# A change to a kernel

A Trainium2 kernel in Tile. Each change is traced through the code before it is run; then its result is given, and at the end why.

## The inputs

From the reference program:

~~~python
D_MODEL = 1024
BATCH = 1
SEQ = 512
DEPTH = 2
HEAD_DIM = 64
HEADS_A = 8
VDIM_A = 2 * HEAD_DIM
WIDTH_A = HEADS_A * VDIM_A
DILATED_GROUPS = ((128, 1), (512, 4), (2048, 16))
N_GROUPS_B = 3
HEADS_PER_GROUP_B = 4
HEADS_B = N_GROUPS_B * HEADS_PER_GROUP_B
WIDTH_B = HEADS_PER_GROUP_B * HEAD_DIM
D_FF = 4 * D_MODEL
ROPE_THETA = 500000.0
ROT_FRACTION = 4
Q_BLOCK = 128
EPS = 1e-6
NEG_INF = -1e30
Q_A_COLS = HEADS_A * 2 * HEAD_DIM
K_A_COLS = HEADS_A * 2 * HEAD_DIM
V_A_COLS = HEADS_A * VDIM_A
QKV_B_COLS = HEADS_B * HEAD_DIM
GATE_COLS = 2 * D_MODEL
IN_COLS = Q_A_COLS + K_A_COLS + V_A_COLS + 3 * QKV_B_COLS + GATE_COLS
IN_SPLITS = (
    Q_A_COLS,
    Q_A_COLS + K_A_COLS,
    Q_A_COLS + K_A_COLS + V_A_COLS,
    Q_A_COLS + K_A_COLS + V_A_COLS + QKV_B_COLS,
    Q_A_COLS + K_A_COLS + V_A_COLS + 2 * QKV_B_COLS,
    Q_A_COLS + K_A_COLS + V_A_COLS + 3 * QKV_B_COLS,
)
kernel_name = "hybrid_diffattn_dilated_encoder"
def setup_inputs(seed: int = 0) -> dict:
    key = jax.random.key(seed)
    ks = jax.random.split(key, 20)
    D = D_MODEL
    nrm = lambda k, shape, s: jax.random.normal(k, shape, jnp.float32) * s
    x = nrm(ks[0], (BATCH, SEQ, D), 1.0)
    c = nrm(ks[1], (BATCH, D), 1.0)
    offsets = jax.random.randint(ks[2], (BATCH, 1), 0, 1024, dtype=jnp.int32)
    positions = (jnp.arange(SEQ, dtype=jnp.int32)[None, :] + offsets).astype(jnp.int32)
    return {
        "x": x,
        "c": c,
        "positions": positions,
        "ada_w": nrm(ks[3], (DEPTH, D, 6 * D), D ** -0.5),
        "ada_b": nrm(ks[4], (DEPTH, 6 * D), 0.02),
        "norm_mix_g": 1.0 + nrm(ks[5], (DEPTH, D), 0.02),
        "norm_mlp_g": 1.0 + nrm(ks[6], (DEPTH, D), 0.02),
        "w_in": nrm(ks[7], (DEPTH, D, IN_COLS), D ** -0.5),
        "qk_gain_a": 1.0 + nrm(ks[8], (DEPTH, 2, HEAD_DIM), 0.02),
        "lambda_a": nrm(ks[9], (DEPTH, 4, HEAD_DIM), 0.1),
        "subln_g_a": 1.0 + nrm(ks[10], (DEPTH, VDIM_A), 0.02),
        "qk_gain_b": 1.0 + nrm(ks[11], (DEPTH, 2, HEAD_DIM), 0.02),
        "w_branch_a": nrm(ks[12], (DEPTH, WIDTH_A, D), WIDTH_A ** -0.5),
        "w_branch_b": nrm(ks[13], (DEPTH, WIDTH_B, D), WIDTH_B ** -0.5),
        "gate_bias": nrm(ks[14], (DEPTH, GATE_COLS), 0.02),
        "w_out": nrm(ks[15], (DEPTH, D, D), D ** -0.5),
        "w_mlp_up": nrm(ks[16], (DEPTH, D, D_FF), D ** -0.5),
        "w_mlp_down": nrm(ks[17], (DEPTH, D_FF, D), D_FF ** -0.5),
    }
def setup_inputs(seed=0):
    import zlib
    import numpy as np
    out = dict(_drawn_inputs(seed))
    spreads = {}
    factors = {'norm_mix_g': 8.0,
     'norm_mlp_g': 2.74,
     'qk_gain_a': 8.0,
     'lambda_a': 8.0,
     'subln_g_a': 8.0,
     'qk_gain_b': 8.0,
     'gate_bias': 8.0}
    for name, (base, spread) in spreads.items():
        noise = np.random.default_rng([zlib.crc32(name.encode()), seed]).standard_normal(out[name].shape)
        drawn = base * np.exp(spread * noise) if base else spread * noise
        out[name] = __import__('jax').numpy.asarray(drawn.astype(out[name].dtype))
    for name, factor in factors.items():
        out[name] = (out[name] * factor).astype(out[name].dtype)
    return out
~~~

## The kernel

This version passes the check below.

~~~python
import math
from contextlib import ExitStack
import numpy as np
import concourse.bass as bass
import concourse.tile as tile
from concourse import mybir
from concourse._compat import with_exitstack
F32 = mybir.dt.float32
R32 = mybir.dt.float32r
BF = mybir.dt.bfloat16
I32 = mybir.dt.int32
AF = mybir.ActivationFunctionType
OP = mybir.AluOpType
AX = mybir.AxisListType
DEPTH = 2
D = 1024
NT = 4
KT = 8
HEADS = 8
NFF = 32
FCH = 4
EPS = 1e-6
NEG = -1e30
ROT = 16
THETA = 500000.0
NB_Q = 14
def _pi_parts():
    two_pi = 2.0 * math.pi
    c1 = round(two_pi * 2.0 ** 8) / 2.0 ** 8
    c2 = round((two_pi - c1) * 2.0 ** 19) / 2.0 ** 19
    c3 = two_pi - c1 - c2
    return c1, c2, c3
@with_exitstack
def trunk(ctx, tc, x, c, pos, ada_w, ada_b, g_mix, g_mlp, w_qkv, w_gate, gain_a, gain_b, lam_a,
          subln, w_ba, w_bb, gate_b, w_out, w_up, w_down, out):
    nc = tc.nc
    pool = lambda name, bufs=1, space=bass.MemoryType.SB: ctx.enter_context(
        tc.tile_pool(name=name, bufs=bufs, space=space))
    PS = bass.MemoryType.PSUM
    consts = pool("consts")
    smallp = pool("small", 24)
    bigp = pool("big", 24)
    rawp = pool("raw", 4)
    wp = pool("w", 5)
    halfp = pool("half", 10)
    pp = pool("p", 2)
    sp = pool("scr", 2)
    accp = pool("acc", 2, PS)
    ssp = pool("ss", 3, PS)
    tpp = pool("tp", 2, PS)
    pvp = pool("pv", 1, PS)
    dram = pool("dram", 1, bass.MemoryType.DRAM)
    def nosync(after, before):
        tc.add_manual_dep(after.ins, before.ins.name,
                          mybir.DependencyInfo(mybir.DependencyClass.NoSync,
                                               mybir.DependencyReason.DATA), reason="order")
    small = lambda shape, name: smallp.tile(shape, F32, name=name, tag="s")
    ordered = {"on": False}
    class Ordered:
        def __init__(self, eng):
            self.eng, self.last = eng, None
        def __getattr__(self, name):
            f = getattr(self.eng, name)
            def call(*a, **k):
                ins = f(*a, **k)
                if ordered["on"] and self.last is not None:
                    nosync(ins, self.last)
                self.last = ins
                return ins
            return call
    T_, V_, S_, G_ = Ordered(nc.tensor), Ordered(nc.vector), Ordered(nc.scalar), Ordered(nc.gpsimd)
    matmul = T_.matmul
    transpose = T_.transpose
    big = lambda shape, dt, name: bigp.tile(shape, dt, name=name, tag="big")
    turns = [0]
    def acc(wide=True):
        turns[0] += 1
        if wide and turns[0] % 5 >= 2:
            return ssp.tile([128, 512], F32, name="acc", tag="s")
        return accp.tile([128, 512], F32, name="acc", tag="acc")
    tps = lambda: tpp.tile([128, 4, 128], F32, name="tp", tag="tp")
    cbc = consts.tile([128, D], F32, name="cbc")
    nc.sync.dma_start(cbc, bass.AP(tensor=c.tensor, offset=c.offset, ap=[[0, 128], [1, D]]))
    ii = sp.tile([128, 128], F32, name="ii", tag="sq")
    G_.iota(ii, pattern=[[-1, 128]], base=0, channel_multiplier=1,
                   allow_small_or_imprecise_dtypes=True)
    identr = consts.tile([128, 128], R32, name="identr")
    V_.tensor_scalar(identr, ii, 0.0, None, op0=OP.is_equal)
    ident = identr.bitcast(F32)
    half_neg = consts.tile([128, 8], F32, name="half_neg")
    V_.memset(half_neg, -0.5)
    xr = {}
    def load_x(t, src):
        xt = big([128, D], F32, "xt")
        nc.sync.dma_start(xt, src[t])
        return xt
    modT, nscale, nlam, sg, gb = {}, {}, {}, {}, {}
    for l in range(DEPTH):
        modT[l] = consts.tile([128, 48], F32, name=f"modT{l}")
    silu_i = [S_.activation(cbc, cbc, AF.Silu)]
    adab = {}
    for l in range(DEPTH):
        adab[l] = consts.tile([128, 48], F32, name=f"adab{l}")
        nc.sync.dma_start(adab[l], ada_b[l])
    def ada(l, j):
        raw = rawp.tile([128, D], F32, name="raw", tag="raw")
        nc.sync.dma_start(raw, ada_w[l, j])
        V_.tensor_tensor_reduce(raw, raw, cbc, 1.0, adab[l][:, j:j + 1], OP.mult, OP.add,
                                       modT[l][:, j:j + 1])
    gnorm = {}
    for l in range(DEPTH):
        for m, src in ((0, g_mix), (1, g_mlp)):
            gnorm[l, m] = consts.tile([128, KT], F32, name=f"gn{l}{m}")
            nc.sync.dma_start(gnorm[l, m], src[l])
    post = consts.tile([128, NT], I32, name="post")
    nc.sync.dma_start(post, pos)
    lamt, gaint = {}, {}
    for l in range(DEPTH):
        lamt[l] = sp.tile([128, 4, 64], F32, name="lamt", tag="y")
        nc.sync.dma_start(lamt[l], bass.AP(tensor=lam_a.tensor, offset=lam_a.offset + l * 256,
                                           ap=[[0, 128], [1, 256]]))
        gaint[l] = consts.tile([128, 2, 2, 64], F32, name=f"gain{l}")
        for i, g in enumerate((gain_a, gain_b)):
            nc.sync.dma_start(gaint[l][:, i], bass.AP(tensor=g.tensor, offset=g.offset + l * 128,
                                                      ap=[[0, 128], [1, 128]]))
        sg[l] = consts.tile([128, 1], F32, name=f"sg{l}")
        nc.sync.dma_start(sg[l], subln[l])
        gb[l] = consts.tile([128, 16], F32, name=f"gb{l}")
        nc.sync.dma_start(gb[l], gate_b[l])
    lam_init = {l: 0.8 - 0.6 * math.exp(-0.3 * l) for l in range(DEPTH)}
    for l in range(DEPTH):
        d2 = small([128, 2], "d2")
        lj = sp.tile([128, 2, 64], F32, name="lj", tag="sq")
        lv = lamt[l].rearrange("p (a b) d -> p a b d", b=2)
        V_.tensor_mul(lj, lv[:, :, 0], lv[:, :, 1])
        V_.reduce_sum(d2, lj, axis=AX.X)
        e2 = small([128, 2], "e2")
        silu_i.append(S_.activation(e2, d2, AF.Exp))
        nlam[l] = consts.tile([128, 1], F32, name=f"nlam{l}")
        V_.tensor_sub(nlam[l], e2[:, 1:2], e2[:, 0:1])
        V_.tensor_scalar(nlam[l], nlam[l], -lam_init[l], None, op0=OP.add)
        V_.tensor_scalar(sg[l], sg[l], 1.0 - lam_init[l], None, op0=OP.mult)
    posf = consts.tile([128, NT], F32, name="posf")
    V_.tensor_copy(posf, post)
    inv_freq = (THETA ** (-np.arange(0, ROT, 2) / ROT)).astype(np.float32)
    ang = consts.tile([128, NT, 8], F32, name="ang")
    for i in range(8):
        V_.tensor_scalar(ang[:, :, i], posf, float(inv_freq[i]), None, op0=OP.mult)
    magic = 1.5 * 2.0 ** 23
    kt3 = sp.tile([128, 3, NT, 8], F32, name="kt3", tag="y")
    kk, ka, kb = kt3[:, 0], kt3[:, 1], kt3[:, 2]
    V_.tensor_scalar(kk, ang, 1.0 / (2.0 * math.pi), magic, op0=OP.mult, op1=OP.add)
    V_.tensor_scalar(kk, kk, -magic, None, op0=OP.add)
    V_.tensor_scalar(ka, kk, 1.0 / 2048.0, magic, op0=OP.mult, op1=OP.add)
    V_.tensor_scalar(ka, ka, -magic, 2048.0, op0=OP.add, op1=OP.mult)
    V_.tensor_sub(kb, kk, ka)
    for cp in _pi_parts():
        for kx in (ka, kb):
            V_.scalar_tensor_tensor(ang, kx, -float(cp), ang, op0=OP.mult, op1=OP.add)
    lim = 3.1415925
    V_.tensor_scalar(ang, ang, lim, -lim, op0=OP.min, op1=OP.max)
    sn = consts.tile([128, NT, 8], F32, name="sn")
    cs = consts.tile([128, NT, 8], F32, name="cs")
    silu_i.append(S_.activation(sn, ang, AF.Sin))
    V_.scalar_tensor_tensor(kk, ang, -1.0, ang, op0=OP.mult, op1=OP.min)
    V_.tensor_scalar(kk, kk, math.pi / 2.0, None, op0=OP.add)
    silu_i.append(S_.activation(cs, kk, AF.Sin))
    nsn = consts.tile([128, NT, 8], F32, name="nsn")
    V_.tensor_scalar(nsn, sn, -1.0, None, op0=OP.mult)
    GT = consts.tile([128, NT, 4, 64], F32, name="GT")
    ST = consts.tile([128, NT, 2, 4, 16], F32, name="ST")
    def tables(l):
        g = gaint[l]
        G_.tensor_scalar(g[:, :, 0], g[:, :, 0], 0.125, None, op0=OP.mult)
        g4 = g.rearrange("p a b d -> p (a b) d")
        G_.tensor_copy(GT, g4[:, None].to_broadcast([128, NT, 4, 64]))
        for hf in range(2):
            G_.tensor_mul(
                GT[:, :, :, 8 * hf:8 * hf + 8],
                g4[:, None, :, 8 * hf:8 * hf + 8].to_broadcast([128, NT, 4, 8]),
                cs[:, :, None].to_broadcast([128, NT, 4, 8]))
            for ab in range(2):
                for qk in range(2):
                    G_.tensor_mul(
                        ST[:, :, ab, 2 * qk:2 * qk + 2, 8 * hf:8 * hf + 8],
                        g[:, ab, qk, 8 - 8 * hf:16 - 8 * hf][:, None, None].to_broadcast([128, NT, 2, 8]),
                        (nsn, sn)[hf][:, :, None].to_broadcast([128, NT, 2, 8]))
    mask0 = consts.tile([128, 7, 128], BF, name="mask0")
    mask12 = consts.tile([128, 2, 128], BF, name="mask12")
    def masks():
        ii = sp.tile([128, 128], F32, name="ii", tag="sq")
        G_.iota(ii, pattern=[[-1, 128]], base=0, channel_multiplier=1,
                       allow_small_or_imprecise_dtypes=True)
        mf = pp.tile([128, 7, 128], F32, name="mf", tag="p")
        G_.iota(mf, pattern=[[-1, 7], [-4, 128]], base=3, channel_multiplier=4,
                       allow_small_or_imprecise_dtypes=True)
        V_.scalar_tensor_tensor(mf, mf, -1.0, mf, op0=OP.mult, op1=OP.max)
        V_.tensor_scalar(mask0, mf, 64.0, NEG, op0=OP.is_gt, op1=OP.mult)
        V_.scalar_tensor_tensor(mf[:, 0], ii, -1.0, ii, op0=OP.mult, op1=OP.max)
        V_.tensor_scalar(mask12[:, 0], mf[:, 0], 64.0, NEG, op0=OP.is_gt, op1=OP.mult)
        V_.tensor_scalar(mf[:, 1], ii, 0.25, magic, op0=OP.mult, op1=OP.add)
        V_.tensor_scalar(mf[:, 1], mf[:, 1], -magic, -4.0, op0=OP.add, op1=OP.mult)
        V_.tensor_add(mf[:, 1], mf[:, 1], ii)
        V_.tensor_scalar(mf[:, 1], mf[:, 1], 0.0, -1.0, op0=OP.is_equal, op1=OP.add)
        V_.tensor_scalar(mask12[:, 1], mf[:, 1], -NEG, None, op0=OP.mult)
    def split_w(src, n=1024, scale=None, eng=None):
        raw = rawp.tile([128, 1024], F32, name="raw", tag="raw")
        nc.sync.dma_start(raw[:, :n], src)
        hi = wp.tile([128, 1024], R32, name="wh", tag="wh")
        lo = wp.tile([128, 1024], R32, name="wl", tag="wl")
        if scale is None:
            S_.activation(hi[:, :n], raw[:, :n], AF.Copy)
            (eng or V_).tensor_sub(lo[:, :n], raw[:, :n], hi[:, :n].bitcast(F32))
        else:
            S_.activation(hi[:, :n], raw[:, :n], AF.Copy, scale=scale)
            V_.scalar_tensor_tensor(lo[:, :n], raw[:, :n], scale, hi[:, :n].bitcast(F32),
                                           op0=OP.mult, op1=OP.subtract)
        return hi, lo
    def mm3(o, sh, sl, mh, ml, start, stop):
        matmul(o, sh, mh, start=start, stop=False)
        matmul(o, sh, ml, start=False, stop=False)
        matmul(o, sl, mh, start=False, stop=stop)
    def rsq(o, a, n):
        G_.tensor_scalar(a, a, EPS, None, op0=OP.add)
        G_.tensor_tensor(o, a, half_neg[:, :n], op=OP.pow)
    def norm(l, m, t, xt, aT, hT):
        n = pp.tile([128, D], F32, name="n", tag="p")
        ms = small([128, 1], "ms")
        rs = small([128, 1], "rs")
        S_.activation(n, xt, AF.Square, scale=1.0 / 32.0, accum_out=ms)
        rsq(rs, ms, 1)
        S_.activation(n, xt, AF.Copy, scale=rs)
        bT = modT[l][:, 24 * m:24 * m + 8]
        for q in range(2):
            tp = tps()
            for k in range(4):
                transpose(tp[:, k], n[:, (4 * q + k) * 128:(4 * q + k + 1) * 128], ident)
            h32 = sp.tile([128, 4, 128], F32, name="h32", tag="f512", bufs=6)
            for k in range(4):
                kt = 4 * q + k
                cols = slice(128 * t, 128 * t + 128)
                V_.tensor_scalar(h32[:, k], tp[:, k], aT[:, kt:kt + 1], bT[:, kt:kt + 1],
                                        op0=OP.mult, op1=OP.add)
                S_.activation(hT[kt][:, 0, cols], h32[:, k], AF.Copy)
                V_.tensor_sub(hT[kt][:, 1, cols], h32[:, k], hT[kt][:, 0, cols].bitcast(F32))
    def affine(l, m):
        aT = small([128, KT], "aT")
        sc = modT[l][:, 24 * m + 8:24 * m + 16]
        V_.scalar_tensor_tensor(aT, sc, 1.0, gnorm[l, m], op0=OP.add, op1=OP.mult)
        return aT
    def grow(l, m):
        g = pp.tile([128, D], F32, name="grow", tag="p")
        for q in range(2):
            tp = tps()
            for k in range(4):
                j = 24 * m + 16 + 4 * q + k
                transpose(tp[:, k], modT[l][:, j:j + 1].to_broadcast([128, 128]), ident)
            S_.activation(g[:, 512 * q:512 * q + 512], tp.rearrange("p a b -> p (a b)"), AF.Copy)
        return g
    def qkv(l, p, ab, hT):
        w, kv = [], []
        def load(i):
            w.append(split_w(w_qkv[l, p, i], 768))
        def begin():
            kv.extend([big([128, 2, 512], R32, "q2"), big([128, 2, 512], R32, "k2"),
                       halfp.tile([128, 512], R32, name="kl", tag="half"),
                       halfp.tile([128, NT, 128], F32, name="v", tag="half")])
        def slot(t):
            st = {}
            tk = slice(128 * t, 128 * t + 128)
            def part(k0, k1, f=None):
                if k0 == 0:
                    if t == 0:
                        begin()
                    st["ps"] = acc(False)
                for kt in range(k0, k1):
                    wh, wl = w[kt // 2]
                    cw = slice(384 * (kt % 2), 384 * (kt % 2) + 384)
                    mm3(st["ps"][:, :384], hT[kt][:, 0, tk], hT[kt][:, 1, tk], wh[:, cw], wl[:, cw],
                        kt == 0, kt == KT - 1)
                if k1 == KT and f is not None:
                    f(st["ps"][:, 384:512])
            def post1():
                ps, v = st["ps"], kv[3]
                ps4 = ps[:, :256].rearrange("p (a d) -> p a d", d=64)
                sq = sp.tile([128, 4, 64], F32, name="sq", tag="sq")
                S_.activation(sq, ps4, AF.Square, scale=0.125)
                S_.activation(v[:, t], ps[:, 256:384], AF.Copy)
                ms = small([128, 4], "ms4")
                rs = small([128, 4], "rs4")
                V_.reduce_sum(ms, sq, axis=AX.X)
                rsq(rs, ms, 4)
                y = st["y"] = sp.tile([128, 4, 64], F32, name="y", tag="y")
                g = GT[:, t, 2 * ab:2 * ab + 2][:, :, None].to_broadcast([128, 2, 2, 64])
                V_.tensor_mul(y.rearrange("p (a b) d -> p a b d", b=2),
                              ps4.rearrange("p (a b) d -> p a b d", b=2), g)
                sw = sp.tile([128, 4, 2, 8], F32, name="sw")
                V_.tensor_mul(sw, ps4[:, :, :16].rearrange("p a (h d) -> p a h d", h=2)[:, :, ::-1],
                              ST[:, t, ab].rearrange("p a (h d) -> p a h d", h=2))
                G_.tensor_add(y[:, :, :16], y[:, :, :16], sw.rearrange("p a h d -> p a (h d)"))
                G_.tensor_mul(y, y, rs[:, :, None].to_broadcast([128, 4, 64]))
            def post2():
                y = st["y"]
                T = sp.tile([128, 12, 64], R32, name="T", tag="T", bufs=3)
                S_.activation(T[:, 0:10:3], y, AF.Copy)
                V_.tensor_copy(T[:, 5:9:3], y[:, 2:4])
                V_.tensor_sub(T[:, 1:3], y[:, 0:2], T[:, 0:4:3].bitcast(F32))
                V_.tensor_sub(T[:, 10:12], y[:, 2:4], T[:, 6:10:3].bitcast(F32))
                st["T"] = T.rearrange("p a d -> p (a d)")
            def turn():
                q2, k2, kl, _ = kv
                T = st["T"]
                tp = tps()
                for i, a in enumerate((0, 128, 320, 512)):
                    transpose(tp[:, i].bitcast(R32), T[:, a:a + 128], identr)
                S_.activation(q2[:, :, tk], tp[:, 0:2], AF.Copy)
                S_.activation(k2[:, :, tk], tp[:, 2:4], AF.Copy)
            def turn_kl(o):
                transpose(o.bitcast(R32), st["T"][:, 640:768], identr)
                V_.tensor_copy(kv[2][:, tk], o)
            return {"parts": [lambda f: part(0, 3), lambda f: part(3, 6), lambda f: part(6, 8, f)],
                    "turn": turn, "kl": turn_kl, "post1": post1, "post2": post2}
        return {"kv": kv, "load": load, "slots": [slot(t) for t in range(NT)]}
    last_exp = [None]
    def scores(o, c, qt, kv, ks):
        q2, k2, kl, _ = kv
        matmul(o, q2[:, c, qt], k2[:, c, ks], start=True, stop=False)
        r = slice(64 * c, 64 * c + 64)
        matmul(o, q2[r, c, qt], kl[r, ks], start=False, stop=True)
    def to_T(src, dst):
        tp = tps()
        for t in range(NT):
            transpose(tp[:, t], src[:, t], ident)
        tpf = tp.rearrange("p a b -> p (a b)")
        S_.activation(dst[:, 0], tpf, AF.Copy)
        V_.tensor_sub(dst[:, 1], tpf, dst[:, 0].bitcast(F32))
    def att_a(l, kv, oaT):
        st = {}
        def begin():
            st["pv"] = pvp.tile([128, NT, 128], F32, name="pv", tag="pv")
            st["r"] = small([128, NT, 2], "r0")
        def tile_(t):
            u = {}
            qt = slice(128 * t, 128 * t + 128)
            def score():
                if t == 0:
                    begin()
                nm = small([128, 2], "nm")
                p = u["p"] = pp.tile([128, 2, 512], F32, name="p", tag="p")
                sm = u["sm"] = small([128, 2], "sm")
                ss = [ssp.tile([128, 512], F32, name="s", tag="s") for _ in range(2)]
                for cc in range(2):
                    scores(ss[cc], cc, qt, kv, slice(0, 512))
                    V_.reduce_max(nm[:, cc:cc + 1], ss[cc], axis=AX.X, negate=True)
                    last_exp[0] = S_.activation(p[:, cc], ss[cc], AF.Exp, bias=nm[:, cc:cc + 1],
                                                accum_out=sm[:, cc:cc + 1])
            def mix():
                p, sm, r2 = u["p"], u["sm"], st["r"][:, t]
                V_.reciprocal(r2, sm)
                rho = small([128, 1], "rho")
                V_.scalar_tensor_tensor(rho, sm[:, 0:1], nlam[l], r2[:, 1:2], op0=OP.mult, op1=OP.mult)
                V_.scalar_tensor_tensor(p[:, 0], p[:, 1], rho, p[:, 0], op0=OP.mult, op1=OP.add)
            def turn():
                tp = tps()
                for k in range(4):
                    transpose(tp[:, k], u["p"][:, 0, 128 * k:128 * k + 128], ident)
                u["wT"] = sp.tile([128, 4, 128], F32, name="wT", tag="f512", bufs=6)
                S_.activation(u["wT"], tp, AF.Copy)
            def value():
                for k in range(4):
                    matmul(st["pv"][:, t], u["wT"][:, k], kv[3][:, k], start=k == 0, stop=k == 3)
            def leave():
                pv = st["pv"]
                if t == 0:
                    st["so"] = small([128, NT], "so")
                    st["o"] = sp.tile([128, NT, 128], F32, name="o", tag="f512", bufs=6)
                o = st["o"]
                S_.activation(o[:, t], pv[:, t], AF.Square, scale=st["r"][:, t, 0:1],
                              accum_out=st["so"][:, t:t + 1])
                S_.activation(o[:, t], pv[:, t], AF.Copy)
                if t == NT - 1:
                    after()
            return {"score": (0, score), "mix": (0, mix), "turn": (2, turn), "value": (2, value),
                    "leave": (3, leave)} | ({"out": (4, lambda: to_T(st["o"], oaT))} if t == NT - 1 else {})
        def after():
            r0, so, o = st["r"][:, :, 0], st["so"], st["o"]
            G_.tensor_scalar(so, so, 1.0 / 128.0, EPS, op0=OP.mult, op1=OP.add)
            f = small([128, NT], "f")
            G_.tensor_tensor(f, so, half_neg[:, :NT], op=OP.pow)
            G_.tensor_mul(f, f, r0)
            G_.tensor_mul(o, o, f[:, :, None].to_broadcast([128, NT, 128]))
        return [tile_(t) for t in range(NT)]
    def att_b(kvs, obT):
        st = {}
        def begin():
            st["pv"] = pvp.tile([128, NT, 2, 64], F32, name="pvb", tag="pv")
            st["sum"] = small([128, NT, 2], "sall")
        def tile_(t, hd):
            u = {}
            qt = slice(128 * t, 128 * t + 128)
            hc = slice(64 * hd, 64 * hd + 64)
            def score():
                if t == 0 and hd == 0:
                    begin()
                s0 = ssp.tile([128, 512], F32, name="s0", tag="s")
                s1 = ssp.tile([128, 512], F32, name="s1", tag="s")
                scores(s0, hd, qt, kvs[0], slice(0, 512))
                for g in (1, 2):
                    scores(s1[:, 128 * g - 128:128 * g], hd, qt, kvs[g], qt)
                e = u["e"] = pp.tile([128, 6, 128], F32, name="e", tag="p")
                n1 = small([128, 1], "n1")
                n2 = small([128, 1], "n2")
                V_.tensor_tensor_reduce(
                    e[:, 0:4].rearrange("p a b -> p (a b)"), s0,
                    mask0[:, 3 - t:7 - t].rearrange("p a b -> p (a b)"),
                    -1.0, 1e38, OP.add, OP.min, n1)
                V_.tensor_tensor_reduce(
                    e[:, 4:6].rearrange("p a b -> p (a b)"), s1[:, 0:256],
                    mask12.rearrange("p a b -> p (a b)"), -1.0, n1, OP.add, OP.min, n2)
                last_exp[0] = S_.activation(e, e, AF.Exp, bias=n2, scale=-1.0,
                                                   accum_out=st["sum"][:, t, hd:hd + 1])
            def turn():
                u["wT"] = []
                for a, n in ((0, 4), (4, 2)):
                    tp = tps()
                    for k in range(n):
                        transpose(tp[:, k], u["e"][:, a + k], ident)
                    wt = sp.tile([128, 4, 128], F32, name="wT", tag="f512", bufs=6)
                    S_.activation(wt[:, :n], tp[:, :n], AF.Copy)
                    u["wT"].append(wt)
            def value():
                pv = st["pv"]
                for k in range(4):
                    matmul(pv[:, t, hd], u["wT"][0][:, k], kvs[0][3][:, k, hc], start=k == 0, stop=False)
                for g in (1, 2):
                    matmul(pv[:, t, hd], u["wT"][1][:, g - 1], kvs[g][3][:, t, hc],
                           start=False, stop=g == 2)
            return {"score": (0, score), "turn": (1, turn), "value": (1, value)} | (
                {"leave": (2, after), "out": (3, lambda: to_T(st["o"], obT))}
                if t == NT - 1 and hd == 1 else {})
        def after():
            rb = small([128, NT, 2], "rb")
            V_.reciprocal(rb, st["sum"])
            o = st["o"] = sp.tile([128, NT, 128], F32, name="ob", tag="f512", bufs=6)
            V_.tensor_mul(o.rearrange("p t (a d) -> p t a d", a=2), st["pv"],
                                 rb[:, :, :, None].to_broadcast([128, NT, 2, 64]))
        return [tile_(t, hd) for t in range(NT) for hd in range(2)]
    def proj_T(w, kts, srcT, o=None):
        ps = acc() if o is None else o
        for i, kt in enumerate(kts):
            wh, wl, c0 = w[i]
            cw = slice(c0, c0 + 128)
            mm3(ps, wh[:, cw], wl[:, cw], srcT[kt][:, 0], srcT[kt][:, 1], i == 0, i == len(kts) - 1)
        return ps
    NRAW = 3
    LAG = 2
    AHEAD = 4
    for i in range(16):
        ada(0, (i % 2) * 8 + i // 2)
    tables(0)
    masks()
    for l in range(DEPTH):
        aT = affine(l, 0)
        hT = [big([128, 2, 512], R32, "hT") for _ in range(KT)]
        for t in range(NT):
            if l == 0:
                xr[t] = load_x(t, x)
            norm(l, 0, t, xr[t], aT, hT)
        if l == 0:
            xsrc = x
        else:
            xsrc = x2d
        oaT = [big([128, 2, 512], R32, "oaT") for _ in range(HEADS)]
        obT = [big([128, 2, 512], R32, "obT") for _ in range(2)]
        pieces = [qkv(l, p, int(p < 6), hT) for p in range(NB_Q)]
        gates = {}
        def gate_slot(j, i):
            st = {}
            def load():
                st["w"] = split_w(w_gate[l, 8 * i + j])
            def part(k0, k1):
                if k0 == 0:
                    if i == 0:
                        gates[j] = [halfp.tile([128, 512], F32, name="gate", tag="half") for _ in range(2)]
                    if "w" not in st:
                        load()
                    st["ps"] = acc(j >= NRAW)
                wh, wl = st["w"]
                for kt in range(k0, k1):
                    cw = slice(128 * kt, 128 * kt + 128)
                    mm3(st["ps"], wh[:, cw], wl[:, cw], hT[kt][:, 0], hT[kt][:, 1], kt == 0, kt == KT - 1)
                if k1 == KT:
                    src = st["ps"]
                    if j < NRAW:
                        S_.activation(gates[j][i], src, AF.Copy)
                        src = gates[j][i]
                    st["src"] = src
                    if j >= NRAW:
                        sigmoid()
            def sigmoid():
                ins = S_.activation(gates[j][i], st["src"], AF.Sigmoid,
                                           bias=gb[l][:, 8 * i + j:8 * i + j + 1])
                nosync(ins, last_exp[0])
            return {"parts": [lambda f: part(0, 3), lambda f: part(3, 6), lambda f: part(6, 8)],
                    "sigmoid": sigmoid, "load": load}
        slots = []
        for p in range(NB_Q):
            slots += pieces[p]["slots"]
        gslots = [gate_slot(j, i) for j in range(NRAW) for i in range(2)]
        slots += gslots
        due = {}
        tiles = []
        for hf in range(2):
            kvs = [pieces[3 * hf + g]["kv"] for g in range(3)]
            for k, tl in enumerate(att_b(kvs, obT[hf])):
                tiles.append((12 + LAG + 12 * hf + k // 2, k % 2, tl))
        for h in range(HEADS):
            for k, tl in enumerate(att_a(l, pieces[6 + h]["kv"], oaT[h])):
                tiles.append((28 + LAG + 4 * h + k, 0, tl))
        for at, side, tl in tiles:
            for name, (d, stage) in tl.items():
                due.setdefault((at + d, side, name), []).append(stage)
        nq = 4 * NB_Q
        loads = {}
        for p in range(1, NB_Q):
            for i, (ds, at) in enumerate(((-3, 0), (-1, 1), (-1, 2), (0, 0))):
                loads.setdefault((4 * p + ds, at), []).append(lambda p=p, i=i: pieces[p]["load"](i))
        for k in range(nq, len(slots)):
            loads.setdefault((k - 1, 1), []).append(slots[k]["load"])
        for i in range(4):
            pieces[0]["load"](i)
        ordered["on"] = True
        for k in range(max(len(slots), max(x[0] for x in due) + 1)):
            def run(*names):
                for side, n in names:
                    for f in due.get((k, side, n), []):
                        f()
            def load(at):
                for f in loads.get((k, at), []):
                    f()
            parts = slots[k]["parts"] if k < len(slots) else [lambda f: None] * 3
            if 1 <= k <= nq:
                slots[k - 1]["post1"]()
            run((0, "leave"), (1, "leave"))
            load(0)
            parts[0](None)
            run((0, "turn"), (0, "score"))
            load(1)
            run((0, "mix"))
            if 1 <= k <= nq:
                slots[k - 1]["post2"]()
            parts[1](None)
            load(2)
            run((1, "turn"), (1, "score"))
            kl = None
            if LAG <= k < nq + LAG:
                slots[k - LAG]["turn"]()
                kl = slots[k - LAG]["kl"]
            parts[2](kl)
            if kl is not None and k >= nq:
                kl(tps()[:, 0])
            run((0, "value"), (1, "value"), (0, "out"), (1, "out"))
        ordered["on"] = False
        for g in gslots:
            g["sigmoid"]()
        x1 = {}
        zT = []
        wb = None
        for j in range(KT):
            for jj in range(NRAW if j == 0 else j + AHEAD, min(j + 1 + AHEAD, KT)):
                for i in range(2):
                    for f in gate_slot(jj, i)["parts"]:
                        f(None)
            if l == 0:
                for i in range(4):
                    ada(0, 16 + 4 * j + i)
            gt = gates[j]
            wh, wl = split_w(w_ba[l, j], scale=sg[l])
            psa = proj_T([(wh, wl, 128 * k) for k in range(KT)], range(KT), oaT)
            if j % 4 == 0:
                wb = split_w(w_bb[l, j // 4])
            psb = proj_T([(wb[0], wb[1], 256 * (j % 4) + 128 * k) for k in range(2)], range(2), obT)
            za = sp.tile([128, 512], F32, name="za", tag="f512", bufs=6)
            zb = sp.tile([128, 512], F32, name="zb", tag="f512", bufs=6)
            V_.tensor_mul(za, psa, gt[0])
            V_.tensor_mul(zb, psb, gt[1])
            G_.tensor_add(za, za, zb)
            z = big([128, 2, 512], R32, "zT")
            S_.activation(z[:, 0], za, AF.Copy)
            V_.tensor_sub(z[:, 1], za, z[:, 0].bitcast(F32))
            zT.append(z)
        if l + 1 < DEPTH:
            tables(l + 1)
        gm = grow(l, 0)
        for cc in range(2):
            w = [split_w(w_out[l, cc, i]) for i in range(4)]
            cs_ = slice(512 * cc, 512 * cc + 512)
            for t in range(NT):
                if cc == 0:
                    x1[t] = load_x(t, xsrc)
                ps = acc()
                tk = slice(128 * t, 128 * t + 128)
                for kt in range(KT):
                    wh, wl = w[kt // 2]
                    cw = slice(512 * (kt % 2), 512 * (kt % 2) + 512)
                    mm3(ps, zT[kt][:, 0, tk], zT[kt][:, 1, tk], wh[:, cw], wl[:, cw], kt == 0, kt == KT - 1)
                d = sp.tile([128, 512], F32, name="d", tag="f512", bufs=6)
                V_.tensor_mul(d, ps, gm[:, cs_])
                V_.tensor_add(x1[t][:, cs_], x1[t][:, cs_], d)
        aT = affine(l, 1)
        hT = [big([128, 2, 512], R32, "hF") for _ in range(KT)]
        for t in range(NT):
            norm(l, 1, t, x1[t], aT, hT)
        gf = grow(l, 1)
        if l + 1 < DEPTH:
            x2d = dram.tile([NT, 128, D], F32, name=f"x2d{l}")
        for fc in range(NFF // FCH):
            uT = []
            for f in range(FCH):
                j = fc * FCH + f
                wh, wl = split_w(w_up[l, j])
                ps = acc()
                halves = 2 if j < 3 else 1
                for hv in range(halves):
                    wd = 512 // halves
                    hs = slice(hv * wd, hv * wd + wd)
                    for kt in range(KT):
                        kc = slice(128 * kt, 128 * kt + 128)
                        mm3(ps[:, hs], wh[:, kc], wl[:, kc], hT[kt][:, 0, hs], hT[kt][:, 1, hs],
                            kt == 0, kt == KT - 1)
                r = sp.tile([128, 512], F32, name="r", tag="f512", bufs=6)
                q = sp.tile([128, 512], F32, name="q", tag="f512", bufs=6)
                u = big([128, 2, 512], R32, "uT")
                S_.activation(r, ps, AF.Relu)
                V_.scalar_tensor_tensor(q, ps, 0.0, r, op0=OP.max, op1=OP.mult)
                S_.activation(u[:, 0], q, AF.Copy)
                V_.tensor_sub(u[:, 1], q, u[:, 0].bitcast(F32))
                uT.append(u)
            for cc in range(2):
                w = [split_w(w_down[l, fc, cc, i]) for i in range(2)]
                cs_ = slice(512 * cc, 512 * cc + 512)
                for t in range(NT):
                    ps = acc()
                    tk = slice(128 * t, 128 * t + 128)
                    for f in range(FCH):
                        wh, wl = w[f // 2]
                        cw = slice(512 * (f % 2), 512 * (f % 2) + 512)
                        mm3(ps, uT[f][:, 0, tk], uT[f][:, 1, tk], wh[:, cw], wl[:, cw], f == 0, f == FCH - 1)
                    d = sp.tile([128, 512], F32, name="d", tag="f512", bufs=6)
                    V_.tensor_mul(d, ps, gf[:, cs_])
                    last = fc == NFF // FCH - 1
                    (V_ if last else G_).tensor_add(x1[t][:, cs_], x1[t][:, cs_], d)
                    if last and l == DEPTH - 1:
                        nc.sync.dma_start(out[t, :, cs_], x1[t][:, cs_])
            if l + 1 < DEPTH:
                for i in range(6):
                    ada(l + 1, fc * 6 + i)
        if l + 1 < DEPTH:
            for t in range(NT):
                nc.sync.dma_start(x2d[t], x1[t])
                xr[t] = x1[t]
_ORDER = ["x", "c", "pos", "ada_w", "ada_b", "g_mix", "g_mlp", "w_qkv", "w_gate", "gain_a", "gain_b",
          "lam_a", "subln", "w_ba", "w_bb", "gate_b", "w_out", "w_up", "w_down"]
def _layout(i):
    C = np.ascontiguousarray
    a = {}
    a["x"] = C(np.asarray(i["x"])[0].reshape(128, NT, D).transpose(1, 0, 2))
    a["c"] = C(i["c"])
    a["pos"] = C(np.asarray(i["positions"])[0].reshape(128, NT))
    a["ada_w"] = C(np.asarray(i["ada_w"]).transpose(0, 2, 1)).reshape(DEPTH, 48, 128, D)
    a["ada_b"] = C(np.asarray(i["ada_b"]).reshape(DEPTH, 48, 128).transpose(0, 2, 1))
    a["g_mix"] = C(np.asarray(i["norm_mix_g"]).reshape(DEPTH, KT, 128).transpose(0, 2, 1))
    a["g_mlp"] = C(np.asarray(i["norm_mlp_g"]).reshape(DEPTH, KT, 128).transpose(0, 2, 1))
    w = np.asarray(i["w_in"]).reshape(DEPTH, 4, 2, 128, -1)
    starts = [[o + 256 * g + 128 * hf for o in (3072, 3840, 4608)] for hf in range(2) for g in range(3)]
    starts += [[o + 128 * h for o in (0, 1024, 2048)] for h in range(HEADS)]
    pieces = []
    for st in starts:
        pc = np.concatenate([w[..., s:s + 128] for s in st], axis=-1)
        pieces.append(pc.transpose(0, 1, 3, 2, 4).reshape(DEPTH, 4, 128, 768))
    a["w_qkv"] = C(np.stack(pieces, axis=1))
    def stationary(m):
        dd, k, n = m.shape
        return C(m.reshape(dd, k // 128, 128, n // 128, 128).transpose(0, 3, 2, 1, 4)).reshape(
            dd, n // 128, 128, k)
    def moving(m):
        dd, k, n = m.shape
        return C(m.reshape(dd, k // 256, 2, 128, n // 512, 512).transpose(0, 4, 1, 3, 2, 5)).reshape(
            dd, n // 512, k // 256, 128, 1024)
    a["w_gate"] = stationary(np.asarray(i["w_in"])[:, :, 5376:])
    a["w_ba"] = stationary(np.asarray(i["w_branch_a"]))
    a["w_bb"] = C(stationary(np.asarray(i["w_branch_b"])).reshape(DEPTH, 2, 4, 128, 256)
                  .transpose(0, 1, 3, 2, 4)).reshape(DEPTH, 2, 128, 1024)
    a["w_out"] = moving(np.asarray(i["w_out"]))
    a["w_up"] = stationary(np.asarray(i["w_mlp_up"]))
    wd = moving(np.asarray(i["w_mlp_down"]))
    nf = NFF // FCH
    a["w_down"] = C(wd.reshape(DEPTH, 2, nf, FCH // 2, 128, 1024).transpose(0, 2, 1, 3, 4, 5))
    a["gain_a"] = C(i["qk_gain_a"])
    a["gain_b"] = C(i["qk_gain_b"])
    a["lam_a"] = C(i["lambda_a"])
    a["subln"] = C(np.asarray(i["subln_g_a"]).reshape(DEPTH, 128, 1))
    a["gate_b"] = C(np.asarray(i["gate_bias"]).reshape(DEPTH, 16, 128).transpose(0, 2, 1))
    return a
def kernel(**inputs):
    import concourse.bacc as bacc
    from concourse.bass_utils import run_bass_kernel_spmd
    a = _layout(inputs)
    nc = bacc.Bacc("TRN2", target_bir_lowering=False, num_devices=1, dynamic_dma_scratch_size=1024)
    arrays, args = {}, []
    for name in _ORDER:
        arrays[f"in_{name}"] = a[name]
        args.append(nc.dram_tensor(f"in_{name}", a[name].shape, mybir.dt.from_np(a[name].dtype),
                                   kind="ExternalInput").ap())
    args.append(nc.dram_tensor("out_x", (NT, 128, D), F32, kind="ExternalOutput").ap())
    with tile.TileContext(nc) as tc:
        trunk(tc, *args)
    r = run_bass_kernel_spmd(nc, [arrays], core_ids=[0])
    y = np.asarray(r.results[0]["out_x"])
    return np.ascontiguousarray(y.transpose(1, 0, 2)).reshape(1, 512, D)
~~~

## The check

Each version is built for the chip and then run in the instruction-level simulator with its race detector on. The run must end, and the outputs must be finite and agree with the reference within bounds. A version can fail by a data race, a semaphore race, a deadlock, NaN or inf, wrong values, a read of memory that it has not written, or a refusal by the build. The simulator fills memory that was never written with NaN and refuses most reads of bytes that still belong to an earlier tile. Tile gives a tile its slot at its first write; tiles of one tag take their slots in the order in which the code first writes them, while other ready work may be reordered; a deadlock over slots is found when the kernel is built.

## Change 1, to the kernel above

~~~diff
--- before.py
+++ after.py
@@ -94,24 +94,26 @@
         xt = big([128, D], F32, "xt")
         nc.sync.dma_start(xt, src[t])
         return xt
-    modT, nscale, nlam, sg, gb = {}, {}, {}, {}, {}
+    modT, nlam, sg, gb = {}, {}, {}, {}
     for l in range(DEPTH):
         modT[l] = consts.tile([128, 48], F32, name=f"modT{l}")
-    silu_i = [S_.activation(cbc, cbc, AF.Silu)]
+    S_.activation(cbc, cbc, AF.Silu)
+    for t in range(NT):
+        xr[t] = load_x(t, x)
     adab = {}
     for l in range(DEPTH):
         adab[l] = consts.tile([128, 48], F32, name=f"adab{l}")
         nc.sync.dma_start(adab[l], ada_b[l])
+    gnorm = {}
+    for l in range(DEPTH):
+        for m, src in ((0, g_mix), (1, g_mlp)):
+            gnorm[l, m] = consts.tile([128, KT], F32, name=f"gn{l}{m}")
+            nc.sync.dma_start(gnorm[l, m], src[l])
     def ada(l, j):
         raw = rawp.tile([128, D], F32, name="raw", tag="raw")
         nc.sync.dma_start(raw, ada_w[l, j])
         V_.tensor_tensor_reduce(raw, raw, cbc, 1.0, adab[l][:, j:j + 1], OP.mult, OP.add,
                                        modT[l][:, j:j + 1])
-    gnorm = {}
-    for l in range(DEPTH):
-        for m, src in ((0, g_mix), (1, g_mlp)):
-            gnorm[l, m] = consts.tile([128, KT], F32, name=f"gn{l}{m}")
-            nc.sync.dma_start(gnorm[l, m], src[l])
     post = consts.tile([128, NT], I32, name="post")
     nc.sync.dma_start(post, pos)
     lamt, gaint = {}, {}
@@ -135,7 +137,7 @@
         V_.tensor_mul(lj, lv[:, :, 0], lv[:, :, 1])
         V_.reduce_sum(d2, lj, axis=AX.X)
         e2 = small([128, 2], "e2")
-        silu_i.append(S_.activation(e2, d2, AF.Exp))
+        S_.activation(e2, d2, AF.Exp)
         nlam[l] = consts.tile([128, 1], F32, name=f"nlam{l}")
         V_.tensor_sub(nlam[l], e2[:, 1:2], e2[:, 0:1])
         V_.tensor_scalar(nlam[l], nlam[l], -lam_init[l], None, op0=OP.add)
@@ -161,10 +163,10 @@
     V_.tensor_scalar(ang, ang, lim, -lim, op0=OP.min, op1=OP.max)
     sn = consts.tile([128, NT, 8], F32, name="sn")
     cs = consts.tile([128, NT, 8], F32, name="cs")
-    silu_i.append(S_.activation(sn, ang, AF.Sin))
+    S_.activation(sn, ang, AF.Sin)
     V_.scalar_tensor_tensor(kk, ang, -1.0, ang, op0=OP.mult, op1=OP.min)
     V_.tensor_scalar(kk, kk, math.pi / 2.0, None, op0=OP.add)
-    silu_i.append(S_.activation(cs, kk, AF.Sin))
+    S_.activation(cs, kk, AF.Sin)
     nsn = consts.tile([128, NT, 8], F32, name="nsn")
     V_.tensor_scalar(nsn, sn, -1.0, None, op0=OP.mult)
     GT = consts.tile([128, NT, 4, 64], F32, name="GT")
@@ -258,7 +260,19 @@
             S_.activation(g[:, 512 * q:512 * q + 512], tp.rearrange("p a b -> p (a b)"), AF.Copy)
         return g
     def qkv(l, p, ab, hT):
-        w, kv = [], []
+        w, kv, sts = [], [], []
+        def outer(kt):
+            if kt == 0:
+                begin()
+                for t in range(NT):
+                    pool_, tag = ((ssp, "s"), (ssp, "s"), (ssp, "s"), (pvp, "pv"))[t]
+                    sts[t]["ps"] = pool_.tile([128, 512], F32, name="acc", tag=tag)
+            wh, wl = w[kt // 2]
+            cw = slice(384 * (kt % 2), 384 * (kt % 2) + 384)
+            for t in range(NT):
+                tk = slice(128 * t, 128 * t + 128)
+                mm3(sts[t]["ps"][:, :384], hT[kt][:, 0, tk], hT[kt][:, 1, tk], wh[:, cw], wl[:, cw],
+                    kt == 0, kt == KT - 1)
         def load(i):
             w.append(split_w(w_qkv[l, p, i], 768))
         def begin():
@@ -267,6 +281,7 @@
                        halfp.tile([128, NT, 128], F32, name="v", tag="half")])
         def slot(t):
             st = {}
+            sts.append(st)
             tk = slice(128 * t, 128 * t + 128)
             def part(k0, k1, f=None):
                 if k0 == 0:
@@ -320,7 +335,7 @@
                 V_.tensor_copy(kv[2][:, tk], o)
             return {"parts": [lambda f: part(0, 3), lambda f: part(3, 6), lambda f: part(6, 8, f)],
                     "turn": turn, "kl": turn_kl, "post1": post1, "post2": post2}
-        return {"kv": kv, "load": load, "slots": [slot(t) for t in range(NT)]}
+        return {"kv": kv, "load": load, "outer": outer, "slots": [slot(t) for t in range(NT)]}
     last_exp = [None]
     def scores(o, c, qt, kv, ks):
         q2, k2, kl, _ = kv
@@ -455,17 +470,46 @@
     NRAW = 3
     LAG = 2
     AHEAD = 4
-    for i in range(16):
-        ada(0, (i % 2) * 8 + i // 2)
+    def first_norm():
+        nT = [big([128, 2, 512], F32, "nT") for _ in range(4)]
+        for t in range(NT):
+            ms = small([128, 1], "ms")
+            rs = small([128, 1], "rs")
+            n = pp.tile([128, D], F32, name="n", tag="p")
+            S_.activation(n, xr[t], AF.Square, scale=1.0 / 32.0, accum_out=ms)
+            rsq(rs, ms, 1)
+            V_.tensor_scalar(n, xr[t], rs, None, op0=OP.mult)
+            for q in range(2):
+                tp = tps()
+                for k in range(4):
+                    transpose(tp[:, k], n[:, (4 * q + k) * 128:(4 * q + k + 1) * 128], ident)
+                for i in range(2):
+                    S_.activation(nT[2 * q + i][:, :, 128 * t:128 * t + 128], tp[:, 2 * i:2 * i + 2], AF.Copy)
+        return nT
+    def first_piece(nT, hT, piece):
+        aT = small([128, KT], "aT")
+        for kt in range(KT):
+            ada(0, kt)
+            ada(0, 8 + kt)
+            if kt % 2 == 0:
+                piece["load"](kt // 2)
+            V_.scalar_tensor_tensor(aT[:, kt:kt + 1], modT[0][:, 8 + kt:9 + kt], 1.0,
+                                    gnorm[0, 0][:, kt:kt + 1], op0=OP.add, op1=OP.mult)
+            h32 = sp.tile([128, 512], F32, name="h32", tag="f512", bufs=6)
+            V_.tensor_scalar(h32, nT[kt // 2][:, kt % 2], aT[:, kt:kt + 1], modT[0][:, kt:kt + 1],
+                             op0=OP.mult, op1=OP.add)
+            S_.activation(hT[kt][:, 0], h32, AF.Copy)
+            V_.tensor_sub(hT[kt][:, 1], h32, hT[kt][:, 0].bitcast(F32))
+            piece["outer"](kt)
+    nT = first_norm()
     tables(0)
     masks()
     for l in range(DEPTH):
-        aT = affine(l, 0)
         hT = [big([128, 2, 512], R32, "hT") for _ in range(KT)]
-        for t in range(NT):
-            if l == 0:
-                xr[t] = load_x(t, x)
-            norm(l, 0, t, xr[t], aT, hT)
+        if l > 0:
+            aT = affine(l, 0)
+            for t in range(NT):
+                norm(l, 0, t, xr[t], aT, hT)
         if l == 0:
             xsrc = x
         else:
@@ -522,15 +566,27 @@
                 due.setdefault((at + d, side, name), []).append(stage)
         nq = 4 * NB_Q
         loads = {}
-        for p in range(1, NB_Q):
+        for p in range(1 + (l == 0), NB_Q):
             for i, (ds, at) in enumerate(((-3, 0), (-1, 1), (-1, 2), (0, 0))):
                 loads.setdefault((4 * p + ds, at), []).append(lambda p=p, i=i: pieces[p]["load"](i))
         for k in range(nq, len(slots)):
             loads.setdefault((k - 1, 1), []).append(slots[k]["load"])
-        for i in range(4):
-            pieces[0]["load"](i)
+        done = 0
+        if l == 0:
+            done = NT
+            first_piece(nT, hT, pieces[0])
+            for i in range(4):
+                pieces[1]["load"](i)
+        else:
+            for i in range(4):
+                pieces[0]["load"](i)
+        post_at, turn_at = {}, {}
+        for k in range(nq):
+            if k >= done:
+                post_at[k + 1] = slots[k]
+            turn_at.setdefault(k + LAG if k >= done else k + done + 1, []).append(slots[k])
         ordered["on"] = True
-        for k in range(max(len(slots), max(x[0] for x in due) + 1)):
+        for k in range(done, max(len(slots), max(x[0] for x in due) + 1)):
             def run(*names):
                 for side, n in names:
                     for f in due.get((k, side, n), []):
@@ -539,26 +595,29 @@
                 for f in loads.get((k, at), []):
                     f()
             parts = slots[k]["parts"] if k < len(slots) else [lambda f: None] * 3
-            if 1 <= k <= nq:
-                slots[k - 1]["post1"]()
+            if k in post_at:
+                post_at[k]["post1"]()
             run((0, "leave"), (1, "leave"))
             load(0)
             parts[0](None)
             run((0, "turn"), (0, "score"))
             load(1)
             run((0, "mix"))
-            if 1 <= k <= nq:
-                slots[k - 1]["post2"]()
+            if k in post_at:
+                post_at[k]["post2"]()
             parts[1](None)
             load(2)
             run((1, "turn"), (1, "score"))
-            kl = None
-            if LAG <= k < nq + LAG:
-                slots[k - LAG]["turn"]()
-                kl = slots[k - LAG]["kl"]
-            parts[2](kl)
-            if kl is not None and k >= nq:
-                kl(tps()[:, 0])
+            due_t = turn_at.get(k, [])
+            for sl in due_t:
+                sl["turn"]()
+            inline = len(due_t) == 1 and k < nq
+            parts[2](due_t[0]["kl"] if inline else None)
+            for sl in due_t if not inline else []:
+                sl["kl"](tps()[:, 0])
+            if done <= k < 2 * done:
+                slots[k - done]["post1"]()
+                slots[k - done]["post2"]()
             run((0, "value"), (1, "value"), (0, "out"), (1, "out"))
         ordered["on"] = False
         for g in gslots:
~~~

### Trace

1. Hunks in order.
 - Top: `nscale` and `silu_i` go; four `load_x` calls (tag "big") move before the adab loads; `gnorm` loads move up.
 - `silu_i.append(...)` wrappers become plain activations.
 - `qkv` gains `sts` and `outer(kt)`, with PSUM tiles from `ssp` ("s", 3 bufs) and `pvp` ("pv", 1 buf).
 - `slot` appends its `st` to `sts`; the returned dict gains "outer".
 - The first 16 `ada` calls go; `first_norm` (four `nT` in "big", `n` in "p") and `first_piece` (`aT`, `h32`, `hT`) come.
 - The layer loop runs `affine(l, 0)`/`norm(l, 0, ...)` only for l > 0.
 - Load table starts at p = 2 for l = 0; `done`, `post_at`, `turn_at` are new.
 - Main loop starts at `done`; post, turn and kl go through the tables; extra post1/post2 for k in [done, 2*done).

2. Removed names. Are `nscale` or `silu_i` read anywhere? Every printed use of `silu_i` was an append and all are replaced; `nscale` has no reader. Closed. The removed lines created no semaphore waits by hand.

3. `first_norm` data. `xr[t]` is written by `load_x(t, x)` at the top, before `n` is formed. `rsq` needs `half_neg`, memset earlier, and `ms`, written by `accum_out`. `n` is first squares and is then overwritten by `V_.tensor_scalar(n, xr[t], rs, None, op0=OP.mult)`, a [128,1] fp32 pointer scalar, all operands in SBUF from partition 0. Tile orders the write after write.
 Indices: q=0, i=0 copies `tp[:, 0:2]` (feature blocks 0,1) to `nT[0]`; q=1, i=1 copies blocks 6,7 to `nT[3]`. Shapes are [128,2,128] on both sides. `first_piece` reads `nT[kt // 2][:, kt % 2]`: kt=7 gives `nT[3][:,1]`, block 7. Over t=0..3 all 512 columns are written. Correct.

4. Modulation. `ada(0, kt)` and `ada(0, 8 + kt)` write columns kt and 8+kt of `modT[0]`. At kt=0 the columns 0 and 8 are read; at kt=7, 7 and 15. The formula for `aT` is (1 + scale)·gain, as in `affine`; shift is column kt, which is `bT` for m=0. Does anyone need columns 16..47 earlier? `ada(0, 16 + 4 * j + i)` for j=0..7 writes 16..47 before `grow`. `affine(l, 1)` reads from column 32, later. `gnorm[0,0]` is loaded at the top. Closed.

5. The "big" pool, 24 slots. At the start xt takes 4 and `nT` 4. xt's last reads are in `first_norm`; `xr` is not read by layer 0 afterwards, since `x1[t] = load_x(t, xsrc)` reloads. hT adds 8: at most 16. `nT` is last read at kt=7 and is freed before piece q2/k2 are written in the main loop. From there the count is hT plus piece tiles plus oaT/obT, without any extra tile. Do the delayed turns alter the order? Piece 0's q2/k2 are first written at k=5, piece 1's at k=6: code order, and none is held longer at the end. Closed.

6. PSUM in `outer`. Pools hold acc 2, ss 3, tp 2, pv 1: 8 banks, no growth. At kt=0, tiles t=0,1,2 take all three "s" slots and t=3 takes "pv". A [128,512] fp32 tile is 2 KiB, the bank. The four accumulation groups are open together; the Trainium skill's PSUM page states that a `first_mm` clears bits over the whole bank in the written quadrants, so two in one bank would break. Each is in its own bank here, and start is set only at `kt == 0` on the first of the three matmuls. Stop falls at kt=7. No clash.

7. Who wants "s" or "pv" while they are held? Slot 0's ps is read by post1 at the end of k=4, slot 1's at k=5, slot 2's at k=6, slot 3's (pv) at k=7. In between, `part` uses `acc(False)`, which gives `accp`. The first attention tile is at 12 + LAG = 14, and gates with `wide` come after the loop. No cycle from these holds.

8. Weights, 5 bufs for wh and wl. First piece: `piece["load"]` at kt=0,2,4,6 writes w0..w3, each before `outer(kt)` reads `w[kt // 2]`. Then piece 1 loads four: the first takes the fifth slot, the others take slots freed by finished `outer` reads. Main loop, l=0: piece 2 loads at (5,0), (7,1), (7,2), (8,0). At k=5: 4 of piece 1 plus 1 = 5. At k=7 after `parts[0]` (kt 0..2), w0 of piece 1 has had its last read, so load 1 gets its slot; after `parts[1]` (kt 3..5) w1 and w2 are free; at k=8 w3 is free. Does a load key lie below k=4 and get skipped? The smallest is 5 for p=2; p=1 is loaded by hand, exactly four. Closed.

9. Tables for l=0. `post_at`: slot 4 at 5, …, slot 55 at 56. `turn_at`: slots 0..3 at 5,6,7,8; slots 4.. at 6,7,8,9... So k=5: [0]; k=6: [1,4]; k=7: [2,5]; k=8: [3,6]; k=9: [7]. Post for slot 0 is at the end of k=4, before its turn at 5; slot 3 at the end of k=7, before 8; slot 4 at k=5, before 6. `st["T"]` always exists. For k=5 inline is true and kl writes columns 384..511 of slot 5's acc after its stop. For k=6 inline is false, `parts[2](None)` skips f, and kl goes into two fresh tps tiles; `o` is [128,128] as inline. At k=56, 57 the list has one entry but `k < nq` is false, so `tps()` is used. At k=4 the list is empty and `due_t[0]` is not evaluated.

10. Is T (3 bufs) enough under enforced engine order? After k=4: {0}. k=5: T4 is written, T0 leaves by turn and kl, T1 is written: {4,1}. k=6: T5 makes {4,1,5}, three; T1, T4 leave; T2: {5,2}. k=7: {5,2,6}, leaves 2,5, adds 3: {6,3}. k=8: {6,3,7}, leaves 3,6. Never a fourth. All writers precede the turns that free them in code order. Closed.

11. Other slots in this window. y (2 bufs) lives from post1 to post2: the ordinary pair ends before the extra pair begins. tp (2 bufs): each turn transposes four blocks and two copies release it; the two kl tiles are read by their `tensor_copy` at once. acc (2): slot 4's is read by post1 at k=5, slot 5's at k=6, as spaced before. Half tiles: piece 0's v at k=4, piece 1's v at k=5, kl at 5 and 6; six for the three B pieces, below 10.

12. Consumers of piece 0: `att_b` reads q2, k2, kl at k=14 and v at k=15; slots 0..3 are turned by k=8 and slot 11 at 13. `begin()` runs once for piece 0 through `outer(0)`, since `part` is not called for slots 0..3, and once for piece 1 at k=4 through t=0.

13. Layer 1: `done` = 0, `post_at[k+1]`, `turn_at[k+2]`, and `0 <= k < 0` is never true: the old schedule. `xr[t] = x1[t]` feeds `norm`; `affine(1,0)` follows the layer 0 `ada(l + 1, ...)` calls.

14. `ordered` begins after piece 1's loads; the first ordered instruction on each engine follows the last traced one, which depends on nothing in the loop. `tables(0)` writes GT/ST on GpSimd before post1 reads them; tracked dependencies order that.

15. Forecast: nothing found leads to a failure. The riskiest access is the borrowed "s"/"pv" banks and the merged turns with three T slots; they close by the first attention tile at k=14 and by post1 of slot 3 at k=7. A pass is expected.

Verdict before the run: it passes the check (chance of passing: 91 in 100).

### Result

The version passed the check.

## Why change 1 passed

A near version deadlocked:

~~~text
DeadlockException: Deadlock detected!
Tile raw_963 (needed by I-964, InstDMACopy from kernel.py::210) is waiting for a slot of tag 'raw' (without tag= or offset=, a tile's tag is its name) of pool 'raw' (bufs=4); all of that tag's slots are held by raw_681, raw_845, raw_865, raw_900.
Tile y_675 (needed by I-676, InstTensorTensor from kernel.py::65) is waiting for a slot of tag 'y' (without tag= or offset=, a tile's tag is its name) of pool 'scr' (bufs=2); all of that tag's slots are held by y_647, y_661.
[cut]
~~~

From that version to this one:

~~~diff
--- before.py
+++ after.py
@@ -266,5 +266,5 @@
                 begin()
                 for t in range(NT):
-                    pool_, tag = ((ssp, "s"), (ssp, "s"), (ssp, "s"), (accp, "acc"))[t]
+                    pool_, tag = ((ssp, "s"), (ssp, "s"), (ssp, "s"), (pvp, "pv"))[t]
                     sts[t]["ps"] = pool_.tile([128, 512], F32, name="acc", tag=tag)
             wh, wl = w[kt // 2]
@@ -583,6 +583,7 @@
         post_at, turn_at = {}, {}
         for k in range(nq):
-            post_at.setdefault(k + 1 if k >= done else done + k // 2, []).append(slots[k])
-            turn_at.setdefault(k + LAG if k >= done else done + (k + 2) // 2, []).append(slots[k])
+            if k >= done:
+                post_at[k + 1] = slots[k]
+            turn_at.setdefault(k + LAG if k >= done else k + done + 1, []).append(slots[k])
         ordered["on"] = True
         for k in range(done, max(len(slots), max(x[0] for x in due) + 1)):
@@ -595,6 +596,6 @@
                     f()
             parts = slots[k]["parts"] if k < len(slots) else [lambda f: None] * 3
-            for sl in post_at.get(k, []):
-                sl["post1"]()
+            if k in post_at:
+                post_at[k]["post1"]()
             run((0, "leave"), (1, "leave"))
             load(0)
@@ -603,6 +604,6 @@
             load(1)
             run((0, "mix"))
-            for sl in post_at.get(k, []):
-                sl["post2"]()
+            if k in post_at:
+                post_at[k]["post2"]()
             parts[1](None)
             load(2)
@@ -615,4 +616,7 @@
             for sl in due_t if not inline else []:
                 sl["kl"](tps()[:, 0])
+            if done <= k < 2 * done:
+                slots[k - done]["post1"]()
+                slots[k - done]["post2"]()
             run((0, "value"), (1, "value"), (0, "out"), (1, "out"))
         ordered["on"] = False
~~~

The place where the near version got stuck is the staging tile `y` of pool `scr`, which has two slots. `post1` first writes a `y`, and `post2` of the same slot reads it last.

In the near version, `done + k // 2` put slots 2 and 3 at k=5, where `k + 1` also put slot 4. The loop `for sl in post_at.get(k, [])` ran three `post1` calls before any `post2`. With `ordered["on"]`, each engine keeps code order, so the `post2` reads that would free a slot come after the third `post1`. That matches `y_675` waiting while `y_647` and `y_661` hold both slots. That these are slots 4, 2 and 3 is likely, since the message does not name them. The wait of `raw_963` is likely a consequence on the ordered engines.

The passing version has at most one `post_at` entry per k. The extra pair, `slots[k - done]["post1"]()` then `["post2"]()`, runs after that pair has finished. At k=5 slot 4 completes both halves before slot 1 starts, so a third live `y` is never demanded.

The deciding rule comes from the code (`bufs=2`, enforced engine order) and the message: a new tile waits for a slot whose release must not sit behind it. `T` peaks at three of its three slots, at k=6, 7 and 8.

On a chip. No chip run of this version is shown, and a pass in the simulator leaves that open.

The trace in hindsight. The forecast was right. Step 11 decided it with "the ordinary pair ends before the extra pair begins", which is exactly what the near version lacked. Step 10's count of `T` recounts correctly: {4,1,5}, {5,2,6}, {6,3,7}. Steps 8 and 9 also recount: the loads fall at k=5, 7, 7, 8, and the turn lists are [0], [1,4], [2,5], [3,6], [7]. Step 5's 16 big tiles hold. The pass settles the slot questions of steps 5, 8, 10 and 11 for the build. No step rested on left-out lines.

To carry over. When a change reschedules producer and consumer stages under forced engine order, count per trip the tiles of one tag still held from earlier trips plus the producers of that tag that run before the first consumer that frees a slot, and compare that with its `bufs`.
